# A change to a kernel

A Trainium2 kernel in Tile for eight cores. Each change is traced through the code before it is run; then its result is given, and at the end why.

## The inputs

From the reference program:

~~~python
D_MODEL = 1024
BATCH = 1
SEQ = 128
DEPTH = 1
DEC_BATCH = 1
DEC_SEQ = 512
PAST_LEN = 128
GRID_W = 64
D_HYENA = 1024
N_HEADS = 16
HEAD_DIM = 64
D_ATTN = N_HEADS * HEAD_DIM
WIN_ROWS_MAX = 8
WIN_COLS = 16
FILTER_EMB = 33
FILTER_BANDS = (FILTER_EMB - 1) // 2
FILTER_HIDDEN = 64
DECAY_TARGET = 1e-2
FAST_DECAY_PCT = 0.3
SLOW_DECAY_PCT = 1.5
MIN_DECAY = math.log(DECAY_TARGET) / SLOW_DECAY_PCT
MAX_DECAY = math.log(DECAY_TARGET) / FAST_DECAY_PCT
DECAY_SHIFT = 0.05
LN_EPS = 1e-5
ALPHA = (2.0 * DEPTH) ** 0.25
BETA = (8.0 * DEPTH) ** -0.25
D_IN = 4 * D_HYENA + 4 * D_ATTN + 2 * D_MODEL
NEG_INF = -1e30
kernel_name = "hyena_natten_gated_deepnorm_step"
~~~

The reference program's inputs, by name, type and shape, before any split over the cores:

~~~text
x_prompt: bfloat16 [1, 128, 1024]
x_sample: bfloat16 [1, 512, 1024]
c: bfloat16 [1, 1024]
cache_k: bfloat16 [1, 1, 128, 16, 64]
cache_v: bfloat16 [1, 1, 128, 16, 64]
c_ctx: bfloat16 [1024]
w_ada: bfloat16 [1, 1024, 3072]
b_ada: bfloat16 [1, 3072]
w_in: bfloat16 [1, 1024, 10240]
conv_w: bfloat16 [1, 3, 3072]
conv_b: bfloat16 [1, 3072]
filt_w1: bfloat16 [1, 33, 64]
filt_b1: bfloat16 [1, 64]
filt_w2: bfloat16 [1, 64, 64]
filt_b2: bfloat16 [1, 64]
filt_w3: bfloat16 [1, 64, 2048]
filt_freq: bfloat16 [1, 2, 64]
hyena_d: bfloat16 [1, 1024]
rpb: bfloat16 [1, 16, 15, 31]
w_bh: bfloat16 [1, 1024, 1024]
w_ba: bfloat16 [1, 1024, 1024]
w_out: bfloat16 [1, 1024, 1024]
ln_g: bfloat16 [1, 1024]
ln_b: bfloat16 [1, 1024]
~~~

## The kernel

This version passes the check below.

~~~python
import math
import ml_dtypes
import numpy as np
import concourse.bass as bass
from concourse import mybir
from concourse.replica_groups import get_cc_xor_peer_info
BF = mybir.dt.bfloat16
F32 = mybir.dt.float32
ACT = mybir.ActivationFunctionType
ALU = mybir.AluOpType
AX = mybir.AxisListType
MESH = ("core_a", "core_b", "hbm")
GROUPS = [list(range(8))]
NEG = -1e30
ALPHA = 2.0 ** 0.25
LN_EPS = 1e-5
BANDS = 16
def input_shard_spec():
    return {
        "cache_k": (None, None, None, MESH, None),
        "cache_v": (None, None, None, MESH, None),
        "rpb": (None, MESH, None, None),
        "hyena_d": (None, MESH),
        "c": (None, MESH),
        "c_ctx": (MESH,),
        "w_ada": (None, MESH, None),
    }
def bf(a):
    return np.ascontiguousarray(np.asarray(a, np.float64).astype(np.float32).astype(ml_dtypes.bfloat16))
def zfeat(L):
    t = np.linspace(0.0, 1.0, L).astype(np.float32).astype(np.float64)[:, None]
    bands = np.linspace(1e-4, BANDS - 1, BANDS).astype(np.float32).astype(np.float64)[None]
    w = 2.0 * math.pi * np.arange(L, dtype=np.float64)[:, None] / L
    return np.concatenate([t, np.cos(bands * w), -np.sin(bands * w)], axis=-1)
def make_consts():
    zs, zp = zfeat(512), zfeat(128)
    z = np.concatenate([zs[0::2], zs[1::2], zp], 0).T
    hi = bf(z).astype(np.float64)
    zc = bf(np.concatenate([hi, z - hi], 0).reshape(66, 8, 80).transpose(1, 0, 2).reshape(528, 80))
    deltas = np.abs(np.linspace(math.log(1e-2) / 1.5, math.log(1e-2) / 0.3, 1024))
    ts, tp = np.linspace(0, 1, 512), np.linspace(0, 1, 128)
    dec = np.concatenate(
        [
            (np.exp(-np.concatenate([ts[0::2], ts[1::2]])[:, None] * deltas) + 0.05) * 2.0 ** -9,
            (np.exp(-tp[:, None] * deltas) + 0.05) * 2.0 ** -7,
        ],
        0,
    )
    dec = bf(dec.reshape(5, 128, 8, 128).transpose(2, 1, 0, 3).reshape(8 * 128, 640))
    f = np.arange(256)
    t = np.arange(256)
    th = math.pi / 1024
    te = np.outer(2 * t, 2 * f + 1) * th
    to = np.outer(2 * t + 1, 2 * f + 1) * th
    tile2 = lambda m: m.reshape(2, 128, 256).transpose(1, 0, 2).reshape(128, 512)
    fw = [tile2(m) for m in (np.cos(te), np.sin(te), np.cos(to), np.sin(to))]
    iv = [tile2(m) for m in (np.cos(te).T, np.sin(te).T)]
    a = np.outer(np.arange(128), 2 * np.arange(128) + 1) * (math.pi / 256)
    xp = [np.cos(a), np.sin(a), np.cos(a).T, np.sin(a).T]
    dft = bf(np.concatenate(fw + iv + xp, 1))
    q2 = np.arange(128) % 16
    qc = (15 - q2)[:, None]
    kc24, kc32 = np.arange(24)[None], np.arange(32)[None]
    inw = lambda kc, c0: np.where((kc >= c0) & (kc < c0 + 16), 0.0, NEG)
    m0 = inw(kc24, np.clip(qc - 8, 0, 48))
    m1 = inw(kc32, qc)
    m3 = inw(kc24 + 40, np.clip(48 + qc - 8, 0, 48))
    al = bf(ALPHA).astype(np.float64)
    ey = np.eye(128)[:, 0:80]
    misc = bf(np.concatenate([np.eye(128), np.eye(128)[::-1], m0, m1, m3, al * ey, (ALPHA - al) * ey], 1))
    return zc, dec, dft, misc
def kernel(tc, ins, outs):
    nc = tc.nc
    zc_np, dec_np, dft_np, misc_np = make_consts()
    zc_d = nc.inline_tensor(zc_np, name="zc_const")
    dec_d = nc.inline_tensor(dec_np, name="dec_const")
    dft_d = nc.inline_tensor(dft_np, name="dft_const")
    misc_d = nc.inline_tensor(misc_np, name="misc_const")
    pad_d = nc.inline_tensor(np.zeros((1, 128), ml_dtypes.bfloat16), name="pad_const")
    w_in = ins["w_in"][0].rearrange("(k p) c -> p k c", p=128)
    x_p, x_s = ins["x_prompt"][0], ins["x_sample"][0]
    PE, AC, DV = mybir.EngineType.PE, mybir.EngineType.Activation, mybir.EngineType.DVE
    sync, vec, act, pool = nc.sync, nc.vector, nc.scalar, nc.gpsimd
    from contextlib import ExitStack
    with ExitStack() as es:
        sb = es.enter_context(tc.sbuf_pool(name="sb", bufs=1))
        wk = es.enter_context(tc.sbuf_pool(name="wk", bufs=3))
        dr = es.enter_context(tc.tile_pool(name="dr", bufs=1, space=bass.MemoryType.DRAM))
        pp = es.enter_context(tc.psum_pool(name="pp", bufs=1))
        NB = dict(mm=2, S=2, T=1, O=1, d=2)
        def bank(tag, dt=F32):
            return pp.tile([128, 512 if dt == F32 else 1024], dt, tag=tag, bufs=NB[tag], name="ps_" + tag)
        def mm(out, lhsT, rhs, start, stop):
            nc.tensor.matmul(out, lhsT, rhs, start=start, stop=stop)
        def tt(eng, out, a, b, op):
            eng.tensor_tensor(out=out, in0=a, in1=b, op=op)
        def ts(eng, out, a, s1, s2, op0, op1):
            eng.tensor_scalar(out=out, in0=a, scalar1=s1, scalar2=s2, op0=op0, op1=op1)
        def stt(out, a, s, b, op0, op1):
            vec.scalar_tensor_tensor(out=out, in0=a, scalar=s, in1=b, op0=op0, op1=op1)
        def ftile(name):
            return wk.tile([128, 640], F32, tag="f", bufs=5, name=name)
        cond = sb.tile([128, 2], BF, name="cond")
        early = sb.tile([128, 8192], BF, name="early", tag="early")
        xin = early[:, 0:5120].rearrange("p (n c) -> p n c", n=5)
        wada = early[:, 5120:7168].rearrange("p (j c) -> p j c", j=16)
        wadg = early[:, 7168:8192].rearrange("p (j c) -> p j c", j=8)
        misc = sb.tile([128, 496], BF, name="misc")
        ident, antid = misc[:, 0:128], misc[:, 128:256]
        masks = misc[:, 256:336]
        dalpha = misc[0:80, 336:496].rearrange("p (i t) -> p i t", i=2)
        rowb = sb.tile([24, 128], BF, name="rowb")
        rowf = sb.tile([8, 128], BF, name="rowf")
        rowc = sb.tile([16, 128], BF, name="rowc")
        zc = sb.tile([66, 80], BF, name="zc")
        w1d = sb.tile([66, 128], BF, name="w1d")
        w2d = sb.tile([128, 64], BF, name="w2d")
        warmz = sb.tile([128, 512], BF, name="warmz")
        modl = sb.tile([128, 32], F32, name="modl")
        modlg = sb.tile([128, 16], F32, name="modlg")
        vec.memset(warmz[:], 0.0)
        vec.memset(rowf[:], 0.0)
        vec.memset(rowc[:], 0.0)
        wa = ins["w_ada"][0].rearrange("p (j c) -> p j c", c=128)
        xsr = x_s.rearrange("(n p) d -> p n d", p=128)
        warm = sb.tile([80, 1], F32, name="warm")
        act.activation(warm[:], warmz[0:80, 0:1], ACT.Silu)
        act.dma_start(out=cond[:, 0:1], in_=ins["c"][0].rearrange("(p o) -> p o", o=1))
        sync.dma_start(out=wada, in_=wa[:, 0:16])
        sync.dma_start(out=cond[:, 1:2], in_=ins["c_ctx"][:].rearrange("(p o) -> p o", o=1))
        act.dma_start(out=misc[:], in_=misc_d[:, :])
        act.dma_start(out=rowb[:], in_=ins["b_ada"][0].rearrange("(j c) -> j c", c=128))
        ppid = pool.partition_id()
        pool.dma_start(out=zc[:], in_=zc_d[bass.ds(ppid * 66, 66), :])
        w1s, w2s = ins["filt_w1"][0], ins["filt_w2"][0]
        pool.dma_start(out=w1d[:, 0:64], in_=bass.AP(w1s.tensor, w1s.offset, [[0, 2], [64, 33], [1, 64]]))
        pool.dma_start(out=rowf[0:1, 0:64], in_=ins["filt_b1"][:, :])
        pool.dma_start(out=rowf[1:2, 0:64], in_=ins["filt_b2"][:, :])
        pool.dma_start(out=rowf[2:4, 0:64], in_=ins["filt_freq"][0])
        pool.dma_start(out=w2d[:], in_=bass.AP(w2s.tensor, w2s.offset, [[0, 2], [64, 64], [1, 64]]))
        for n in range(4):
            sync.dma_start(out=xin[:, n], in_=xsr[:, n])
        pid = sync.partition_id()
        pcol = pid * 128
        win = sb.tile([128, 10, 8, 128], BF, name="win")
        SEC = dict(v=0, x1=1, x0=2, gh=3, q=4, k=5, vv=6, ga=7, mh=8, ma=9)
        def load_w(*names):
            for n in names:
                s = SEC[n]
                sync.dma_start(out=win[:, s], in_=w_in[:, :, bass.ds(pcol + s * 1024, 128)])
        csil = sb.tile([128, 2], BF, name="csil")
        def mod_partial(out, w, n):
            ps = bank("d")
            for j in range(n):
                mm(ps[:, 2 * j : 2 * j + 2], w[:, j, :], csil[:], True, True)
            vec.tensor_copy(out=out[:], in_=ps[:, 0 : 2 * n])
        def gather(dst, src, kind="repeat", stream=None):
            pat = "R p f -> S p R f" if kind == "repeat" else "R P S F -> S P R F"
            with tc.collective(replica_groups=GROUPS, shared_outs=[dst], sems=1, stream=stream) as cc:
                (recv,) = cc.sems
                inc = cc.remote_dma_broadcast_einops(dst, src, remote_sem=recv, **{kind: pat})
                cc.wait_inc(recv, inc, acquire=[dst])
        es.enter_context(tc.manual_schedule(engines={PE, AC, DV}))
        for i in range(7):
            mm(bank("mm")[:, :], warmz[:, 0:128], warmz[:], True, True)
        act.activation(csil[:], cond[:], ACT.Silu)
        mod_partial(modl, wada, 16)
        modp = sb.tile([128, 8, 32], F32, name="modp")
        modpg = sb.tile([128, 8, 16], F32, name="modpg")
        gather(modp[:], modl[:])
        mark = dr.tile([1, 2], F32, name="mark")
        sync.dma_start(out=mark[:], in_=modl[0:1, 0:2])
        for i in range(2):
            kk = slice(4 * i, 4 * i + 4)
            sync.dma_start(out=win[:, 0, kk], in_=w_in[:, kk, bass.ds(pcol, 128)])
        sync.dma_start(out=xin[:, 4], in_=x_p)
        load_w("x1")
        sync.dma_start(
            out=rowc[0:9, :], in_=ins["conv_w"][0].rearrange("k (s c) -> (k s) c", s=3)[:, bass.ds(pcol, 128)]
        )
        sync.dma_start(
            out=rowc[9:12, :], in_=ins["conv_b"][0].rearrange("(s c) -> s c", s=3)[:, bass.ds(pcol, 128)]
        )
        sync.dma_start(out=rowc[12:13, :], in_=ins["hyena_d"][:, :])
        rp = dr.tile([1, 1184], BF, name="rp")
        sync.dma_start(out=rp[:, 0:64], in_=pad_d[:, 0:64])
        sync.dma_start(out=rp[:, 64 : 64 + 930], in_=ins["rpb"][:, :, :, :].rearrange("o h a b -> o (h a b)"))
        sync.dma_start(out=rp[:, 994:1122], in_=pad_d[:, :])
        load_w("q", "k")
        sync.dma_start(out=wadg, in_=wa[:, 16:24])
        load_w("vv", "ga")
        brow = sb.tile([128, 2, 256], BF, name="brow")
        rpa = rp[:]
        for r in range(8):
            src = bass.AP(rpa.tensor, rpa.offset + 64 - 8 + r * 31, [[1, 16], [465, 2], [1, 256]])
            sync.dma_start(out=brow[16 * r : 16 * r + 16, :, :], in_=src)
        ck = sb.tile([128, 128], BF, name="ck")
        cv = sb.tile([128, 128], BF, name="cv")
        sync.dma_start(out=ck[:], in_=ins["cache_k"][0, 0].rearrange("t h d -> t (h d)"))
        sync.dma_start(out=cv[:], in_=ins["cache_v"][0, 0].rearrange("t h d -> t (h d)"))
        load_w("x0")
        w3 = sb.tile([64, 2, 128], BF, name="w3")
        sync.dma_start(
            out=w3[:], in_=ins["filt_w3"][0].rearrange("h (s c) -> h s c", s=2)[:, :, bass.ds(pcol, 128)]
        )
        dec = sb.tile([128, 5, 128], BF, name="dec")
        sync.dma_start(out=dec[:], in_=dec_d[bass.ds(pcol, 128), :].rearrange("p (n c) -> p n c", n=5))
        dft = sb.tile([128, 3584], BF, name="dft")
        sync.dma_start(out=dft[:], in_=dft_d[:, :])
        load_w("gh", "mh", "ma")
        wbh = sb.tile([128, 8, 1024], BF, name="wbh")
        wba = sb.tile([128, 8, 1024], BF, name="wba")
        wout = sb.tile([128, 8, 1024], BF, name="wout")
        xres = sb.tile([80, 1024], BF, name="xres")
        lng = sb.tile([80, 2, 1024], BF, name="lng")
        def load_b(t, n):
            src = ins[n][0].rearrange("(k p) c -> p k c", p=128)
            for i in range(4):
                sync.dma_start(out=t[:, 2 * i : 2 * i + 2], in_=src[:, 2 * i : 2 * i + 2])
        load_b(wbh, "w_bh")
        load_b(wba, "w_ba")
        sync.dma_start(out=xres[0:64, :], in_=x_s[bass.ds(pid * 64, 64), :])
        sync.dma_start(out=xres[64:80, :], in_=x_p[bass.ds(pid * 16, 16), :])
        load_b(wout, "w_out")
        for i, n in enumerate(("ln_g", "ln_b")):
            row = ins[n][:, :]
            sync.dma_start(out=lng[:, i], in_=bass.AP(row.tensor, row.offset, [[0, 80], [1, 1024]]))
        hTs = sb.tile([128, 8, 512], BF, name="hTs")
        hTp = sb.tile([128, 8, 128], BF, name="hTp")
        def x_tile(n, eng):
            ps = bank(("mm", "mm", "S", "S", "d")[n], BF)
            for k in range(8):
                nc.tensor.transpose(ps[:, k * 128 : k * 128 + 128], xin[:, n, k * 128 : k * 128 + 128], ident)
            o, i = hTp[:] if n == 4 else hTs[:, :, n * 128 : n * 128 + 128], ps[:].rearrange("p (k t) -> p k t", k=8)
            if eng is act:
                act.copy(out=o, in_=i)
            else:
                vec.tensor_copy(out=o, in_=i)
        colb = sb.tile([128, 24], F32, name="colb")
        ps = bank("T", BF)
        nc.tensor.transpose(ps[:, 0:24], rowb[:], ident[0:24, 0:24])
        vec.tensor_copy(out=colb[:], in_=ps[:, 0:24])
        ts(vec, colb[:, 8:16], colb[:, 8:16], 1.0, 0.0, ALU.add, ALU.add)
        MAGIC = 1.5 * 2.0 ** 23
        colf = sb.tile([128, 8], F32, name="colf")
        fsc = sb.tile([128, 2], F32, name="fsc")
        s1 = sb.tile([128, 80], F32, name="s1")
        hl = sb.tile([128, 80], BF, name="hl")
        hfl = sb.tile([64, 80], BF, name="hfl")
        hf = sb.tile([64, 8, 80], BF, name="hf")
        def sin_layer(P, lhsT, rhs, layer, out):
            uu = wk.tile([128, 80], F32, tag="mlp", bufs=2, name="mlp_u")
            kk = wk.tile([128, 80], F32, tag="mlp", bufs=2, name="mlp_k")
            ps = bank("T")
            mm(ps[0:P, 0:80], lhsT, rhs, True, True)
            col = lambda t: t[0:P, layer : layer + 1]
            ts(vec, uu[0:P], ps[0:P, 0:80], col(colf), col(fsc), ALU.add, ALU.mult)
            ts(vec, kk[0:P], uu[0:P], MAGIC, MAGIC, ALU.add, ALU.subtract)
            tt(vec, uu[0:P], uu[0:P], kk[0:P], ALU.subtract)
            act.activation(out, uu[0:P], ACT.Sin, scale=6.283185)
        mod = sb.tile([128, 24, 2], F32, name="mod")
        def mod_sum(part, j0, n):
            vec.tensor_reduce(
                out=mod[:, j0 : j0 + n].rearrange("p j t -> p (j t)"), in_=part[:].rearrange("p r f -> p f r"),
                axis=AX.X, op=ALU.add,
            )
            tt(vec, mod[:, j0 : j0 + n], mod[:, j0 : j0 + n], colb[:, j0 : j0 + n, None].broadcast_to([128, n, 2]), ALU.add)
        x_tile(0, act)
        x_tile(1, vec)
        x_tile(2, act)
        mod_sum(modp, 0, 16)
        x_tile(3, vec)
        for k in range(8):
            ts(vec, hTs[:, k], hTs[:, k], mod[:, 8 + k, 0:1], mod[:, k, 0:1], ALU.mult, ALU.add)
        def project(name, tags=("mm", "d"), pause=False, prompt=True):
            s = SEC[name]
            a = bank(tags[0])
            for k in range(8):
                mm(a[:, :], win[:, s, k, :], hTs[:, k], k == 0, k == 7)
                if pause and k % 2 == 1 and k < 7:
                    yield None
            yield a
            if prompt:
                b = bank(tags[1])
                for k in range(8):
                    mm(b[:, 0:128], win[:, s, k, :], hTp[:, k], k == 0, k == 7)
                yield b
        def now(name, *tags):
            return list(project(name, tags or ("mm", "d")))
        colc = sb.tile([128, 16], F32, name="colc")
        cwc = lambda tap, s: colc[:, 3 * tap + s : 3 * tap + s + 1]
        cbc = lambda s: colc[:, 9 + s : 10 + s]
        dcol = colc[:, 12:13]
        deferred = []
        def settle(n):
            for _ in range(min(n, len(deferred))):
                deferred.pop(0)()
        def conv(name):
            return ftile("cv1"), sb.tile([128, 640], BF, name="cv_" + name)
        def conv_part(t, s, ps, o0, n):
            t1, o = t
            act.activation(t1[:, o0 : o0 + n], ps[:, 0:n], ACT.Identity, bias=cbc(s), scale=cwc(1, s))
            e = o0 + n - 1
            def left():
                stt(t1[:, o0 + 1 : e + 1], ps[:, 0 : n - 1], cwc(0, s), t1[:, o0 + 1 : e + 1], ALU.mult, ALU.add)
            def right():
                stt(o[:, o0:e], ps[:, 1:n], cwc(2, s), t1[:, o0:e], ALU.mult, ALU.add)
                pool.tensor_copy(out=o[:, e : e + 1], in_=t1[:, e : e + 1])
            if n == 512:
                deferred.append(left)
                deferred.append(right)
            else:
                deferred.append(lambda: (left(), right()))
        qT = sb.tile([128, 640], BF, name="qT")
        kT = sb.tile([128, 640], BF, name="kT")
        vT = sb.tile([128, 512], BF, name="vT")
        vt = sb.tile([128, 5, 128], BF, name="vt")
        kv = sb.tile([128, 2, 128], BF, name="kv")
        kvall = sb.tile([128, 8, 256], BF, name="kvall", tag="kvall")
        bias = sb.tile([128, 2, 640], BF, name="bias")
        ckT = sb.tile([128, 128], BF, name="ckT")
        gate_a = sb.tile([128, 640], BF, name="gate_a")
        gate_h = sb.tile([128, 640], BF, name="gate_h")
        send_a = sb.tile([128, 8, 80], BF, name="send_a")
        send_h = sb.tile([128, 8, 80], BF, name="send_h")
        send_m = sb.tile([128, 2, 8, 80], BF, name="send_m")
        recv_a = sb.tile([128, 8, 80], BF, name="recv_a")
        recv_h = sb.tile([128, 8, 80], BF, name="recv_h")
        recv_m = sb.tile([128, 2, 8, 80], BF, name="recv_m")
        gsel = sb.tile([128, 8, 80], F32, name="gsel")
        eps = sb.tile([80, 1], F32, name="eps")
        def key_order(out, ps):
            v = ps[:].rearrange("p (r c) -> p r c", c=64)
            vec.tensor_copy(
                out=out[:, 64:448].rearrange("p (b r c) -> p b r c", b=3, r=8),
                in_=v[:, :, 8:56].rearrange("p r (b c) -> p b r c", b=3),
            )
            for o, c0 in ((0, 0), (448, 56)):
                act.copy(out=out[:, o : o + 64].rearrange("p (r c) -> p r c", r=8), in_=v[:, :, c0 : c0 + 8])
        def silu_part(out, th, ps, o0, n):
            act.activation(th[:, o0 : o0 + n], ps[:, 0:n], ACT.Tanh, scale=0.5)
            deferred.append(
                lambda: stt(out[:, o0 : o0 + n], th[:, o0 : o0 + n], 1.0, ps[:, 0:n], ALU.add, ALU.mult)
            )
        vec.tensor_copy(out=rowf[:, 64:128], in_=rowf[:, 0:64])
        vec.tensor_copy(out=w1d[:, 64:128], in_=w1d[:, 0:64])
        pv, px, pq_ = project("v"), project("x1"), project("q", ("S", "O"))
        pva = next(pv)
        x_tile(4, act)
        for k in range(8):
            if k % 2:
                ts(pool, hTp[:, k], hTp[:, k], mod[:, 8 + k, 1:2], mod[:, k, 1:2], ALU.mult, ALU.add)
            else:
                act.activation(hTp[:, k], hTp[:, k], ACT.Identity, scale=mod[:, 8 + k, 1:2], bias=mod[:, k, 1:2])
        ps = bank("O", BF)
        nc.tensor.transpose(ps[:, 0:8], rowf[:], ident[0:8, 0:8])
        vec.tensor_copy(out=colf[:], in_=ps[:, 0:8])
        ts(vec, fsc[:], colf[:, 2:4], 1.0 / (2 * math.pi), 0.0, ALU.mult, ALU.add)
        pxa = next(px)
        sin_layer(128, w1d[:], zc[:], 0, s1[:])
        vec.tensor_copy(out=hl[:], in_=s1[:])
        tt(vec, hl[64:128], s1[64:128], hl[64:128], ALU.subtract)
        ps = bank("O", BF)
        nc.tensor.transpose(ps[:, 0:16], rowc[:], ident[0:16, 0:16])
        vec.tensor_copy(out=colc[:], in_=ps[:, 0:16])
        vh, x1 = conv("v"), conv("x1")
        conv_part(vh, 0, pva, 0, 512)
        settle(1)
        pqa = next(pq_)
        conv_part(x1, 1, pxa, 0, 512)
        act.activation(
            qT[:, 0:512].rearrange("p (g r c) -> p g r c", g=4, r=8),
            pqa[:].rearrange("p (r g c) -> p g r c", r=8, g=4), ACT.Copy, scale=0.125,
        )
        sin_layer(64, w2d[:], hl[:], 1, hfl[:])
        act.activation(warm[:], warmz[0:80, 0:1], ACT.Exp)
        gather(hf[:], hfl[:])
        settle(9)
        pvb = next(pv)
        conv_part(vh, 0, pvb, 512, 128)
        pxb = next(px)
        conv_part(x1, 1, pxb, 512, 128)
        settle(9)
        vh, x1 = vh[1], x1[1]
        u = sb.tile([128, 640], BF, name="u")
        pqb = next(pq_)
        act.activation(qT[:, 512:640], pqb[:, 0:128], ACT.Copy, scale=0.125)
        hfv = hf[:].rearrange("p r c -> p (r c)")
        pool.memset(eps[:], LN_EPS)
        a, b = now("k", "S", "O")
        key_order(kT, a)
        act.copy(out=kT[:, 512:640], in_=b[:, 0:128])
        mod_partial(modlg, wadg, 8)
        for h in range(2):
            for bo, w, ro, mo in (
                (0, 8, 8, 0), (64, 16, 16, 8), (192, 16, 0, 24), (320, 16, 16, 40), (448, 16, 0, 56), (576, 8, 16, 72),
            ):
                lo = max(ro - 8, 0)
                tt(
                    pool, bias[:, h, bo : bo + 8 * w].rearrange("p (r c) -> p r c", r=8),
                    brow[:, h, lo : lo + 248].rearrange("p (r c) -> p r c", c=31)[:, :, ro - lo : ro - lo + w],
                    masks[:, None, mo : mo + w].broadcast_to([128, 8, w]), ALU.add,
                )
        ps = bank("mm")
        for k in range(8):
            mm(ps[:, :], win[:, 6, k, :], hTs[:, k], k == 0, k == 7)
        key_order(vT, ps)
        ps = bank("d")
        for k in range(8):
            mm(ps[:, 0:256], hTp[:, k], win[:, 5:7, k, :], k == 0, k == 7)
        act.copy(out=kv[:].rearrange("p a c -> p (a c)"), in_=ps[:, 0:256])
        tt(vec, u[:], vh[:], x1[:], ALU.mult)
        ps = bank("T", BF)
        nc.tensor.transpose(ps[:, 0:128], ck[:], ident)
        act.copy(out=ckT[:], in_=ps[:, 0:128])
        ab_ga = now("ga", "mm", "d")
        ps = bank("O", BF)
        for i, (o, w) in enumerate(((64, 128), (192, 128), (320, 128), (0, 64), (448, 64))):
            nc.tensor.transpose(ps[0:w, i * 128 : i * 128 + 128], vT[:, o : o + w], ident)
        act.copy(out=vt[:, 0:3].rearrange("p a c -> p (a c)"), in_=ps[:, 0:384])
        act.copy(out=vt[0:64, 3:5].rearrange("p a c -> p (a c)"), in_=ps[0:64, 384:640])
        gather(modpg[:], modlg[:])
        gather(kvall[:], kv[:].rearrange("p a c -> p (a c)"))
        for i in range(2):
            sync.dma_start(
                out=outs[2 + i][0, 0].rearrange("t h d -> t (h d)").rearrange("t (r c) -> t r c", r=8),
                in_=kvall[:, :, i * 128 : i * 128 + 128],
            )
        th = ftile("th")
        silu_part(gate_a, th, ab_ga[0], 0, 512)
        silu_part(gate_a, th, ab_ga[1], 512, 128)
        settle(9)
        yall = sb.tile([80, 8192], BF, name="yall", tag="early")
        ysl = (slice(0, 256), slice(256, 512), slice(512, 1024))
        yv = [yall[:, 8 * t.start : 8 * t.stop].rearrange("p (r c) -> p r c", r=8) for t in ysl]
        FW = dft[:, 0:2048].rearrange("p (m k f) -> p m k f", m=4, k=2)
        IV = dft[:, 2048:3072].rearrange("p (m k t) -> p m k t", m=2, k=2)
        XP = dft[:, 3072:3584].rearrange("p (m f) -> p m f", m=4)
        H = sb.tile([128, 2, 2, 2, 128], BF, name="H")
        Hp = sb.tile([128, 2, 128], BF, name="Hp")
        U = sb.tile([128, 2, 2, 2, 128], BF, name="U")
        Up = sb.tile([128, 2, 128], BF, name="Up")
        pq = sb.tile([128, 5, 2, 128], BF, name="pq")
        uT = sb.tile([128, 5, 128], BF, name="uT")
        wpq = sb.tile([64, 3, 128], BF, name="wpq")
        hfz = sb.tile([64, 2, 128], BF, name="hfz")
        flat = lambda t, i: t[:, i].rearrange("p a b c -> p (a b c)")
        def half_transform(par, rhs):
            ps = bank("d")
            for cs in range(2):
                for ft in range(2):
                    o = ps[:, (cs * 2 + ft) * 128 : (cs * 2 + ft) * 128 + 128]
                    for kt in range(2):
                        mm(o, FW[:, 2 * par + cs, kt, ft * 128 : ft * 128 + 128], rhs(2 * par + kt, cs), kt == 0, kt == 1)
            return ps
        def transform(out, outp, rhs):
            e = ftile("tre")
            ps = half_transform(0, rhs)
            act.copy(out=e[:, 0:512], in_=ps[:])
            yield
            ps = half_transform(1, rhs)
            tt(vec, flat(out, 0), e[:, 0:512], ps[:], ALU.add)
            tt(vec, flat(out, 1), e[:, 0:512], ps[:], ALU.subtract)
            yield
            ps = bank("d")
            for cs in range(2):
                mm(ps[:, cs * 128 : cs * 128 + 128], XP[:, cs], rhs(4, cs), True, True)
            act.copy(out=outp[:].rearrange("p a c -> p (a c)"), in_=ps[:, 0:256])
            yield
        def hyena():
            pool.memset(hfz[:], 0.0)
            vec.tensor_copy(out=hfz[:, 0, 0:1], in_=hfv[:, 0:1])
            vec.tensor_copy(out=hfz[:, 1, 0:1], in_=hfv[:, 512:513])
            tt(pool, wpq[:, 0], w3[:, 0], w3[:, 1], ALU.add)
            tt(pool, wpq[:, 1], w3[:, 0], w3[:, 1], ALU.subtract)
            ts(pool, wpq[:, 2], w3[:, 1], -1.0, 0.0, ALU.mult, ALU.add)
            ps = bank("d", BF)
            for n in range(4):
                par, kt = n // 2, n % 2
                nc.tensor.transpose(
                    ps[:, n * 128 : n * 128 + 128],
                    u[:, 0:512].rearrange("p (t e) -> p t e", e=2)[:, kt * 128 : kt * 128 + 128, par], ident,
                )
            nc.tensor.transpose(ps[:, 512:640], u[:, 512:640], ident)
            act.copy(out=uT[:].rearrange("p a c -> p (a c)"), in_=ps[:, 0:640])
            yield
            for ns in ((0, 1), (2, 3), (4,)):
                ps = bank("d")
                for i, n in enumerate(ns):
                    z = {0: 0, 4: 1}.get(n)
                    o = 256 * i
                    mm(ps[:, o : o + 256], hfv[:, n * 128 : n * 128 + 128], wpq[:, 0:2].rearrange("p s c -> p (s c)"), True, z is None)
                    if z is not None:
                        mm(ps[:, o : o + 128], hfz[:, z], wpq[:, 2], False, True)
                w = len(ns)
                tt(
                    vec, pq[:, ns[0] : ns[0] + w], ps[:, 0 : 256 * w].rearrange("p (n s c) -> p n s c", n=w, s=2),
                    dec[:, ns[0] : ns[0] + w, None, :].broadcast_to([128, w, 2, 128]), ALU.mult,
                )
                yield
            yield from transform(U, Up, lambda n, cs: uT[:, n])
            yield from transform(H, Hp, lambda n, cs: pq[:, n, cs])
        def cmul(eng, out, A0, B0, A1, B1, op, shape, tag):
            t0 = wk.tile(shape, BF, tag=tag, bufs=4, name=tag)
            t1 = wk.tile(shape, BF, tag=tag, bufs=4, name=tag)
            tt(eng, t0[:], A0, B0, ALU.mult)
            tt(eng, t1[:], A1, B1, ALU.mult)
            tt(eng, out, t0[:], t1[:], op)
        Y = sb.tile([128, 2, 2, 2, 128], BF, name="Y")
        Yp = sb.tile([128, 2, 128], BF, name="Yp")
        def spectrum():
            AB = sb.tile([128, 2, 2, 2, 128], BF, name="AB")
            sh = [128, 2, 2, 128]
            cmul(pool, AB[:, :, 1], U[:, :, 0], H[:, :, 1], U[:, :, 1], H[:, :, 0], ALU.add, sh, "cm")
            cmul(vec, AB[:, :, 0], U[:, :, 0], H[:, :, 0], U[:, :, 1], H[:, :, 1], ALU.subtract, sh, "cm")
            yield
            sp = [128, 128]
            tt(vec, Y[:, 0, 0], AB[:, 0, 0], AB[:, 1, 0], ALU.add)
            tt(vec, Y[:, 1, 0], AB[:, 0, 0], AB[:, 1, 0], ALU.subtract)
            cmul(vec, Yp[:, 0], Up[:, 0], Hp[:, 0], Up[:, 1], Hp[:, 1], ALU.subtract, sp, "cmp")
            cmul(pool, Yp[:, 1], Up[:, 0], Hp[:, 1], Up[:, 1], Hp[:, 0], ALU.add, sp, "cmp")
            yield
            tt(vec, Y[:, 0, 1], AB[:, 0, 1], AB[:, 1, 1], ALU.add)
            tt(vec, Y[:, 1, 1], AB[:, 0, 1], AB[:, 1, 1], ALU.subtract)
            yield
        yh = ftile("yh")
        def inverse():
            ps = bank("d")
            for par in range(2):
                o = ps[:, par * 256 : par * 256 + 256]
                i = 0
                for ri in range(2):
                    for ft in range(2):
                        mm(o, Y[:, par, ri, ft], IV[:, ri, ft] if par == 0 else FW[:, 2 + ri, ft], i == 0, i == 3)
                        i += 1
            stt(
                yh[:, 0:512].rearrange("p (t e) -> p e t", e=2), u[:, 0:512].rearrange("p (t e) -> p e t", e=2),
                dcol, ps[:].rearrange("p (e t) -> p e t", e=2), ALU.mult, ALU.add,
            )
            stt(
                send_h[:, :, 0:64], yh[:, 0:512].rearrange("p (s c) -> p s c", s=8), 0.5,
                gate_h[:, 0:512].rearrange("p (s c) -> p s c", s=8), ALU.mult, ALU.mult,
            )
            yield
            ps = bank("d")
            for ri in range(2):
                mm(ps[:, 0:128], Yp[:, ri], XP[:, 2 + ri], ri == 0, ri == 1)
            stt(yh[:, 512:640], u[:, 512:640], dcol, ps[:, 0:128], ALU.mult, ALU.add)
            stt(
                send_h[:, :, 64:80], yh[:, 512:640].rearrange("p (s c) -> p s c", s=8), 0.5,
                gate_h[:, 512:640].rearrange("p (s c) -> p s c", s=8), ALU.mult, ALU.mult,
            )
            gather(recv_h[:], send_h[:], "rearrange")
            yield
        st = {}
        def sample(name):
            for r in project(name, pause=True, prompt=False):
                if r is None:
                    yield
            if name == "x0":
                st["x0"] = conv("x0")
                conv_part(st["x0"], 2, r, 0, 512)
            elif name == "gh":
                st["th"] = ftile("th")
                silu_part(gate_h, st["th"], r, 0, 512)
                deferred.append(lambda: tt(vec, gate_h[:, 0:512], gate_h[:, 0:512], st["x0"][1][:, 0:512], ALU.mult))
            else:
                j = ("mh", "ma").index(name)
                act.activation(
                    send_m[:, j, :, 0:64], r[:].rearrange("p (s c) -> p s c", s=8), ACT.Tanh, scale=0.5
                )
                gather(recv_m[:, j], send_m[:, j], "rearrange")
            yield
        def prompts():
            ps = bank("mm")
            for i, name in enumerate(("x0", "gh", "mh", "ma")):
                for k in range(8):
                    mm(ps[:, 128 * i : 128 * i + 128], win[:, SEC[name], k, :], hTp[:, k], k == 0, k == 7)
                if i == 1:
                    yield
            conv_part(st["x0"], 2, ps, 512, 128)
            silu_part(gate_h, st["th"], ps[:, 128:256], 512, 128)
            deferred.append(lambda: tt(vec, gate_h[:, 512:640], gate_h[:, 512:640], st["x0"][1][:, 512:640], ALU.mult))
            act.activation(
                send_m[:, :, :, 64:80], ps[:, 256:512].rearrange("p (j s c) -> p j s c", j=2, s=8), ACT.Tanh, scale=0.5
            )
            yield
        A_, B_, C_, U0, U7 = (vt[:, i] for i in range(5))
        WIN = (
            (0, 192, 0, [(64, 128, A_), (192, 128, cv), (0, 64, U0)]),
            (64, 256, 192, [(0, 128, A_), (128, 128, B_), (256, 128, cv)]),
            (192, 256, 192, [(0, 128, B_), (128, 128, C_), (256, 128, cv)]),
            (320, 192, 448, [(0, 128, C_), (192, 128, cv), (128, 64, U7)]),
        )
        tiles = [(g, h) for g in (4, 0, 1, 2, 3) for h in range(2)]
        def scores(i):
            g, h = tiles[i]
            S = bank("S")
            hs = slice(64 * h, 64 * h + 64)
            if g == 4:
                nk = 128
                mm(S[:, 0:128], qT[hs, 512:640], kT[hs, 512:640], True, True)
            else:
                k0, n, b0, _ = WIN[g]
                q = qT[hs, g * 128 : g * 128 + 128]
                nk = n + 128
                mm(S[:, 0:n], q, kT[hs, k0 : k0 + n], True, False)
                mm(S[:, 0:n], antid, bias[:, h, b0 : b0 + n], False, True)
                mm(S[:, n:nk], q, ckT[hs], True, True)
            nmx = wk.tile([128, 1], F32, tag="nmx", name="nmx")
            vec.tensor_reduce(out=nmx[:], in_=S[:, 0:nk], axis=AX.X, op=ALU.max, negate=True)
            P = wk.tile([128, 384], BF, tag="P", bufs=4, name="P")
            rs = wk.tile([128, 1], F32, tag="rs", bufs=4, name="rs")
            act.activation(P[:, 0:nk], S[:, 0:nk], ACT.Exp, bias=nmx[:], accum_out=rs[:])
            st[i] = [P, rs, nk]
        def norm(i):
            P, rs, nk = st[i]
            ri = wk.tile([128, 1], F32, tag="ri", name="ri")
            vec.reciprocal(out=ri[:], in_=rs[:])
            ts(vec, P[:, 0:nk], P[:, 0:nk], ri[:], 0.0, ALU.mult, ALU.add)
        def chunks_of(i):
            g, _ = tiles[i]
            return [(0, 128, kv[:, 1])] if g == 4 else WIN[g][3]
        def flip(i):
            P, _, _ = st[i]
            ch = chunks_of(i)
            T = bank("T", BF)
            for j, (c, n, _) in enumerate(ch):
                nc.tensor.transpose(T[0:n, j * 128 : j * 128 + 128], P[:, c : c + n], ident)
            PT = wk.tile([128, 3, 128], BF, tag="PT", name="PT")
            nf = sum(1 for c in ch if c[1] == 128)
            act.copy(out=PT[:, 0:nf].rearrange("p a c -> p (a c)"), in_=T[:, 0 : nf * 128])
            if nf < len(ch):
                act.copy(out=PT[0:64, nf], in_=T[0:64, nf * 128 : nf * 128 + 128])
            st[i].append(PT)
        def values(i):
            g, h = tiles[i]
            PT = st[i][3]
            if h == 0:
                st["O"] = bank("O")
            O = st["O"]
            ch = chunks_of(i)
            for j, (_, n, vs) in enumerate(ch):
                mm(O[64 * h : 64 * h + 64, 0:128], vs[0:n, 64 * h : 64 * h + 64], PT[0:n, j], j == 0, j == len(ch) - 1)
            if h == 1:
                if g == 4:
                    o, gt = send_a[:, :, 64:80], gate_a[:, 512:640].rearrange("p (r c) -> p r c", r=8)
                else:
                    o = send_a[:, :, 16 * g : 16 * g + 16]
                    gt = gate_a[:, 0:512].rearrange("p (r c) -> p r c", r=8)[:, :, 16 * g : 16 * g + 16]
                stt(o, O[:, 0:128].rearrange("p (r c) -> p r c", r=8), 0.5, gt, ALU.mult, ALU.mult)
        def rows():
            for v in yv:
                pool.memset(v[:, 1:8], 0.0)
            mod_sum(modpg, 16, 8)
            for sl, n, t in ((slice(0, 64), 64, 0), (slice(64, 80), 16, 1)):
                ts(pool, gsel[:, :, sl], mod[:, 16:24, t : t + 1].broadcast_to([128, 8, n]), 0.5, 0.0, ALU.mult, ALU.add)
            yield
        mT = sb.tile([128, 8, 80], BF, name="mT")
        th_ = sb.tile([128, 8, 80], F32, name="th_")
        tmp = sb.tile([128, 8, 80], F32, name="tmp")
        def branch_mm(pa, w, rv, jc0, jcs):
            for jc in jcs:
                o = (jc - jc0) * 80
                for R in range(8):
                    mm(pa[:, o : o + 80], w[:, R, jc * 128 : jc * 128 + 128], rv[:, R], R == 0, R == 7)
        def branch_out(pa, j, jg):
            sl = slice(jg * 4, jg * 4 + 4)
            stt(
                (th_, tmp)[j][:, sl], recv_m[:, j, sl], 1.0, pa[:, 0:320].rearrange("p (j t) -> p j t", j=4),
                ALU.add, ALU.mult,
            )
            if j:
                tt(vec, mT[:, sl], tmp[:, sl], th_[:, sl], ALU.add)
        def branch(w, rv, j, jg, tag):
            pa = bank(tag)
            branch_mm(pa, w, rv, jg * 4, range(jg * 4, jg * 4 + 4))
            branch_out(pa, j, jg)
        def first_branch():
            for jg in range(2):
                pa = bank("mm")
                branch_mm(pa, wbh, recv_h, jg * 4, (jg * 4, jg * 4 + 1))
                yield
                branch_mm(pa, wbh, recv_h, jg * 4, (jg * 4 + 2, jg * 4 + 3))
                branch_out(pa, 0, jg)
                yield
        def chain(*gens):
            for gen in gens:
                yield from gen()
        extra = chain(hyena, spectrum, inverse)
        fill = chain(lambda: sample("x0"), lambda: sample("gh"), prompts, rows, lambda: sample("mh"), lambda: sample("ma"), first_branch)
        def work():
            for c in "ff" + "ef" * 8 + "eef" * 4 + "f" * 20:
                next(extra if c == "e" else fill, None)
                yield
        todo = work()
        nt = len(tiles)
        spent, total = 0, 35
        slots = 3 * (nt + 3)
        def step(slot):
            nonlocal spent
            while spent * slots < total * (slot + 1):
                spent += 1
                next(todo, None)
                settle(1)
        for i in range(nt + 3):
            if i < nt:
                scores(i)
            if 1 <= i <= nt:
                norm(i - 1)
            step(3 * i)
            if 2 <= i <= nt + 1:
                flip(i - 2)
            step(3 * i + 1)
            if i >= 3:
                values(i - 3)
            step(3 * i + 2)
        gather(recv_a[:], send_a[:], "rearrange", stream="a")
        for _ in todo:
            settle(9)
        branch(wba, recv_a, 1, 0, "S")
        for jc, tag in ((4, "S"), (6, "T")):
            pa = bank(tag)
            branch_mm(pa, wba, recv_a, jc, (jc, jc + 1))
            sl = slice(jc, jc + 2)
            stt(
                tmp[:, sl], recv_m[:, 1, sl], 1.0, pa[:, 0:160].rearrange("p (j t) -> p j t", j=2),
                ALU.add, ALU.mult,
            )
            tt(vec, mT[:, sl], tmp[:, sl], th_[:, sl], ALU.add)
        rT = sb.tile([128, 8, 80], BF, name="rT")
        bst = sb.tile([80, 3, 6], F32, name="bst")
        act.activation(warm[:], eps[:], ACT.Sqrt)
        pr = [bank("d"), bank("d")]
        for h in range(2):
            for i in range(2):
                mm(pr[h][0:80, :], dalpha[:, i], xres[:, 512 * h : 512 * h + 512], i == 0, False)
        def w_out(ks, tag, jgroups):
            po = bank(tag)
            order = [(k, jc) for js in jgroups for k in ks for jc in js]
            for i, (k, jc) in enumerate(order):
                o = (k - ks[0]) * 80
                mm(po[:, o : o + 80], wout[:, jc, k * 128 : k * 128 + 128], mT[:, jc], i == 0, i == len(order) - 1)
            sl = slice(ks[0], ks[-1] + 1)
            tt(vec, rT[:, sl], po[:, 0 : 80 * len(ks)].rearrange("p (k t) -> p k t", k=len(ks)), gsel[:, sl], ALU.mult)
        def token_major(ks):
            for k in ks:
                o = (k % 4) * 128
                mm(pr[k // 4][0:80, o : o + 128], rT[:, k], ident, False, k % 4 == 3)
        w_out(range(0, 4), "O", (range(0, 4), (4, 5), (6, 7)))
        w_out(range(4, 6), "mm", (range(8),))
        token_major(range(0, 4))
        vec.bn_stats(out=bst[:, 0], in_=pr[0][0:80, :])
        w_out(range(6, 8), "mm", (range(8),))
        token_major(range(4, 8))
        for i in range(2):
            vec.bn_stats(out=bst[:, 1 + i], in_=pr[1][0:80, 256 * i : 256 * i + 256])
        mv = sb.tile([80, 2], F32, name="mv")
        vec.bn_aggr(out=mv[:], in_=bst[:])
        rstd = sb.tile([80, 2], F32, name="rstd")
        y = sb.tile([80, 1024], BF, name="y")
        y0 = sb.tile([80, 256], F32, name="y0")
        act.activation(rstd[:, 0:1], mv[:, 1:2], ACT.Sqrt, bias=eps[:])
        stt(y0[:], pr[0][0:80, 0:256], mv[:, 0:1], lng[:, 0, 0:256], ALU.subtract, ALU.mult)
        vec.reciprocal(out=rstd[:, 0:1], in_=rstd[:, 0:1])
        ts(pool, rstd[:, 1:2], mv[:, 0:1], rstd[:, 0:1], -1.0, ALU.mult, ALU.mult)
        stt(y[:, 0:256], y0[:], rstd[:, 0:1], lng[:, 1, 0:256], ALU.mult, ALU.add)
        for sl, src in ((ysl[1], pr[0][0:80, 256:512]), (ysl[2], pr[1][0:80, 0:512])):
            act.activation(y[:, sl], src, ACT.Identity, scale=rstd[:, 0:1], bias=rstd[:, 1:2])
            tt(vec, y[:, sl], y[:, sl], lng[:, 0, sl], ALU.mult)
            tt(vec, y[:, sl], y[:, sl], lng[:, 1, sl], ALU.add)
        with tc.collective(replica_groups=GROUPS, shared_outs=[yall[:]], sems=3) as cc:
            for arm in tc.SwitchCoreId([mybir.EngineType.Pool]):
                rank = arm.logical % 8
                if rank:
                    to = get_cc_xor_peer_info(arm.logical, rank, node_id_4=arm.node_id_4)
                    for c in range(3):
                        cc.remote_dma(
                            yv[c][:, rank], y[:, ysl[c]], remote_sem=cc.sems[c], pid=to.peer_pid,
                            routing_id=to.peer_routing_id, dma_engine_mask=to.peer_dma_mask,
                        )
                else:
                    cc.wait_entry_barrier(synchronizes=[yall[:]])
                    senders = [get_cc_xor_peer_info(arm.logical + r, r, node_id_4=arm.node_id_4) for r in range(1, 8)]
                    inc = sum(bin(s.peer_dma_mask).count("1") for s in senders)
                    for c in range(3):
                        cc.wait_inc(cc.sems[c], inc, acquire=[yv[c]])
        o1 = outs[1][0].rearrange("(r p) d -> p r d", p=64)
        o0 = outs[0][0].rearrange("(r p) d -> p r d", p=16)
        act.dma_start(out=o1[:, 0], in_=y[0:64])
        act.dma_start(out=o0[:, 0], in_=y[64:80])
        for c in range(3):
            sync.dma_start(out=o1[:, 1:8, ysl[c]], in_=yv[c][0:64, 1:8])
            act.dma_start(out=o0[:, 1:8, ysl[c]], in_=yv[c][64:80, 1:8])
~~~

## The check

Each version is built for the chip and then run in the instruction-level simulator with its race detector on. The run must end, and the outputs must be finite and agree with the reference within bounds. A version can fail by a data race, a semaphore race, a deadlock, NaN or inf, wrong values, a read of memory that it has not written, or a refusal by the build. The simulator fills memory that was never written with NaN and refuses most reads of bytes that still belong to an earlier tile. Tile gives a tile its slot at its first write; tiles of one tag take their slots in the order in which the code first writes them, while other ready work may be reordered; a deadlock over slots is found when the kernel is built.

## Change 1, to the kernel above

~~~diff
--- before.py
+++ after.py
@@ -160,7 +160,7 @@
                 (recv,) = cc.sems
                 inc = cc.remote_dma_broadcast_einops(dst, src, remote_sem=recv, **{kind: pat})
                 cc.wait_inc(recv, inc, acquire=[dst])
-        es.enter_context(tc.manual_schedule(engines={PE, AC, DV}))
+        es.enter_context(tc.manual_schedule(engines={PE, AC, DV, mybir.EngineType.Pool}))
         for i in range(7):
             mm(bank("mm")[:, :], warmz[:, 0:128], warmz[:], True, True)
         act.activation(csil[:], cond[:], ACT.Silu)
@@ -207,7 +207,7 @@
         sync.dma_start(out=dec[:], in_=dec_d[bass.ds(pcol, 128), :].rearrange("p (n c) -> p n c", n=5))
         dft = sb.tile([128, 3584], BF, name="dft")
         sync.dma_start(out=dft[:], in_=dft_d[:, :])
-        load_w("gh", "mh", "ma")
+        load_w("mh", "ma", "gh")
         wbh = sb.tile([128, 8, 1024], BF, name="wbh")
         wba = sb.tile([128, 8, 1024], BF, name="wba")
         wout = sb.tile([128, 8, 1024], BF, name="wout")
@@ -561,7 +561,6 @@
                 st["x0"] = conv("x0")
                 conv_part(st["x0"], 2, r, 0, 512)
             elif name == "gh":
-                st["th"] = ftile("th")
                 silu_part(gate_h, st["th"], r, 0, 512)
                 deferred.append(lambda: tt(vec, gate_h[:, 0:512], gate_h[:, 0:512], st["x0"][1][:, 0:512], ALU.mult))
             else:
@@ -572,6 +571,7 @@
                 gather(recv_m[:, j], send_m[:, j], "rearrange")
             yield
         def prompts():
+            st["th"] = ftile("th")
             ps = bank("mm")
             for i, name in enumerate(("x0", "gh", "mh", "ma")):
                 for k in range(8):
@@ -688,9 +688,9 @@
             for gen in gens:
                 yield from gen()
         extra = chain(hyena, spectrum, inverse)
-        fill = chain(lambda: sample("x0"), lambda: sample("gh"), prompts, rows, lambda: sample("mh"), lambda: sample("ma"), first_branch)
+        fill = chain(lambda: sample("x0"), prompts, lambda: sample("mh"), lambda: sample("gh"), lambda: sample("ma"), rows, first_branch)
         def work():
-            for c in "ff" + "ef" * 8 + "eef" * 4 + "f" * 20:
+            for c in "fff" + "ef" * 10 + "eef" * 3 + "f" * 20:
                 next(extra if c == "e" else fill, None)
                 yield
         todo = work()
~~~

### Trace

1. The hunks in order.
- `manual_schedule(engines={PE, AC, DV, ...Pool})`: Pool joins the engines kept in code order. This touches gathers, Pool arithmetic and memsets, and the final Pool arms.
- `load_w("mh", "ma", "gh")`: order of three DMAs into `win` sections 8, 9 and 3.
- `st["th"] = ftile("th")` moves from `sample("gh")` to `prompts`: tag "f", 5 slots.
- `fill` becomes x0, prompts, mh, gh, ma, rows, first_branch: "mm" banks, `gate_h`, `send_m`, collective order.
- The string becomes `"fff" + "ef" * 10 + "eef" * 3 + "f" * 20`.

2. Pool order. Could Pool block on something issued later? Each gather issues its send, then `cc.wait_inc(recv, inc, acquire=[dst])`. Sources (`modl`, `hfl`, `modlg`, `kv`, `send_*`) are written earlier in the code, by engines also in code order. Ready signals apart, a core's send n therefore depends only on earlier work and on peers' earlier sends. All eight cores trace one order: modp, hf, modpg, kvall, recv_m[0], recv_h, recv_m[1], recv_a, yall. Induction over that order leaves no cycle. Pool reading its own output keeps Tile's semaphores. How the builder places ready signals under a manual Pool is not in the printed lines.

3. Loads. `win` is one tile with distinct sections. `SEC[n]` fixes both destination and column, so the swap changes only arrival time.

4. Counting. A sample yields three pauses (k=1,3,5) and one final yield: 4 f-steps. So x0 is f1–4, prompts f5–6, mh f7–10, gh f11–14, ma f15–18, rows f19, first_branch f20–23. The string holds 3+10+3+20 = 36 f, enough. Hyena has 1+3+3+3 = 10 yields (e1–10), spectrum e11–13, inverse e14–15; 16 e are supplied.

5. Is `st["th"]` set before use? prompts starts at f5 and sets it; its `silu_part` runs at f6, gh's at f14. `st["x0"]` is set at f4, before `conv_part(st["x0"], 2, ps, 512, 128)` at f6. Both names exist.

6. Does inverse read a finished `gate_h`? Deferred work is traced one per step by `settle(1)`.
- f4 appends left and right; they go at f4 and e2.
- f6 appends three; they go at f6, e4 and f7. The queue is then empty, and `gate_h[:, 512:640]` is final.
- f14 appends silu and the x0 product. The sequence there is e11 e12 f14 e13 e14 f15: silu at f14, product at e13, then `send_h[:, :, 0:64]` at e14 reads `gate_h`. The margin is zero steps, yet the product is traced first and both are on VectorE. A single leftover item would have given wrong values; the count shows none.

7. `send_m`. The mh gather at f10 sends all 80 columns of `send_m[:, 0]`. Columns 64:80 for both j come from the f6 activation, columns 0:64 from f10's activation just before. The ma gather at f18 is alike. No unwritten byte is sent.

8. "mm" has two banks. Uses: x0 (f1, last read e2), prompts (f5, last read the f6/e4 deferred items), mh (f7), gh (f11), ma (f15), first_branch (f20, f22).
- mh takes x0's bank, released by the right item at e2.
- gh takes prompts' bank; its last PSUM read, the silu item, is traced at e4, before f11.
- ma needs mh's read at f10; first_branch needs gh's silu at f14.
Every release precedes its claimant in code, so ordered engines cannot lock.

9. "f" slots by first write: cv1 v, cv1 x1, th of ga, cv1 x0 (f4), th of gh (f6), tre U (e5), tre H (e8), yh (e14). The first three end in `settle(9)` before the loop, so the last three find slots even while th lives to f14. Within th, 512:640 is written at f6 and 0:512 at f14, each before its reader.

10. Tags "cm" and "cmp": each has four tiles in four slots, with no reuse. `yall` shares "early"; its first write is the memset in `rows` at f19, after the last `wadg` read in `mod_partial(modlg, wadg, 8)`.

11. `rows` is later. `mod[:, 16:24]` and `gsel` are first consumed in `w_out`, after the loop. The 35 steps inside the loop are 32 items plus f17–19, so rows lies inside it; the remainder is drained by `for _ in todo`. recv_h is gathered at e15, before f20; `th_` is complete before `branch(wba, ...)`.

12. No new operand reaches Pool, no tile grows, and the arithmetic is unchanged. The riskiest access is the e14 read of `gate_h`, closed by `settle(1)` at e13. What remains is a manual Pool stream containing collectives and `SwitchCoreId`, where the code shows no cycle. The forecast is a pass, with deadlock the likeliest alternative.

Verdict before the run: it passes the check (chance of passing: 80 in 100).

### Result

The version passed the check.

## Why change 1 passed

A near version read memory that it had not written, or went out of bounds:

~~~text
concourse.bass_interp.WorkerFailure: Worker process crashed during simulation: 1 (exit code 1), 2 (exit code 1), 3 (exit code 1), 4 (exit code 1), 5 (exit code 1), 6 (exit code 1), 7 (exit code 1), 8 (exit code 1)
Worker 1 raised RuntimeError: Attempt to read data for sbuf tensor gate_h_321 (id: 54) accessed memory that's uninitialized
(The other workers' errors are in this exception's `raised`, and on stderr.)
~~~

From that version to this one:

~~~diff
--- before.py
+++ after.py
@@ -689,7 +689,7 @@
                 yield from gen()
         extra = chain(hyena, spectrum, inverse)
-        fill = chain(lambda: sample("x0"), prompts, lambda: sample("mh"), lambda: sample("ma"), lambda: sample("gh"), rows, first_branch)
+        fill = chain(lambda: sample("x0"), prompts, lambda: sample("mh"), lambda: sample("gh"), lambda: sample("ma"), rows, first_branch)
         def work():
-            for c in "ff" + "ef" * 8 + "eef" * 4 + "f" * 20:
+            for c in "fff" + "ef" * 10 + "eef" * 3 + "f" * 20:
                 next(extra if c == "e" else fill, None)
                 yield
~~~

The fragile point is the first step of `inverse`, whose `stt` into `send_h[:, :, 0:64]` reads `gate_h[:, 0:512]`. That read is traced at the fourteenth `e`: hyena takes ten, spectrum three. `gate_h[:, 0:512]` is filled by two deferred items that `sample("gh")` appends on its fourth step.

With x0 taking f1–4, prompts f5–6, mh f7–10 and gh f11–14, the string `"fff" + "ef" * 10 + "eef" * 3` places f14 directly before e13 and e14. `settle(1)` traces the silu item at f14 and the product at e13, one step before the read. The queue was empty, since prompts' three items had gone by f7.

The near version put gh after ma, at f15–18, and its string `"ff" + "ef" * 8 + "eef" * 4` reached e14 just before f13. There `gate_h[:, 0:512]` had no writer yet. The message names `gate_h_321` as uninitialized; by the count, the only read of `gate_h` traced ahead of its writer is that `stt`. By count both edits are needed: the old order with the new string puts e14 before f15, and the new order with the old string puts e14 before f13, against gh ending at f18 and f14 (neither mix run).

The rule, from the code and the message, is that Tile makes a read depend on a write only if that write is traced earlier.

On a chip. No chip run of this version is shown, and a pass in the simulator leaves that open.

The trace in hindsight. The forecast was right. Step 6 decided it: silu at f14, product at e13, read at e14 all recount, as do 36 `f`, 16 `e` and 35 items inside the loop.

Step 11 is false where it says "`mod[:, 16:24]` and `gsel` are first consumed in `w_out`": `mod[:, 16:24]` is read already in `rows`, by the `ts(pool, gsel[:, :, sl], mod[:, 16:24, ...` that fills `gsel`; of the two, `w_out` reads `gsel`. The order stays sound, since `mod_sum(modpg, 16, 8)` comes before that read.

Step 2 left open how ready signals are placed with Pool in code order, which is not printed; the pass settles that no deadlock arises in this build and simulation.

To carry over. When a change reorders interleaved generators or their step string, count the step at which the last deferred write of a buffer is traced against the step that reads it, including the one-per-step draining of the deferred queue.
